# A change to a kernel

A Trainium2 kernel in raw Bass. Each change is traced through the code before it is run; then its result is given, and at the end why.

## The inputs

From the reference program:

~~~python
D_MODEL = 1024
BATCH = 1
SEQ = 512
DEPTH = 2
EPS = 1e-6
CHUNK = 64
HEAD_DIM = 128
HG_HEADS = D_MODEL // 2 // HEAD_DIM
HG_DK = HEAD_DIM
HG_DV = HEAD_DIM
HG_W = HG_HEADS * HG_DK
RET_HEADS = D_MODEL // 2 // HEAD_DIM
RET_DK = HEAD_DIM
RET_DV = HEAD_DIM
RET_W = RET_HEADS * RET_DK
EVEN_SPLITS = (HG_W, HG_W, HG_HEADS * HG_DV, HG_HEADS * HG_DV,
               RET_W, RET_W, RET_HEADS * RET_DV, RET_HEADS * RET_DV)
EVEN_MIX_W = HG_HEADS * HG_DV + RET_HEADS * RET_DV
GLA_HEADS = 4
GLA_K_W = D_MODEL // 2
GLA_V_W = D_MODEL
GLA_DK = GLA_K_W // GLA_HEADS
GLA_DV = GLA_V_W // GLA_HEADS
GLA_RANK = 16
GLA_GATE_NORM = 16.0
ODD_SPLITS = (GLA_K_W, GLA_K_W, GLA_V_W, GLA_V_W, GLA_RANK)
N_EXPERTS = 16
N_GROUPS = 4
EXPERTS_PER_GROUP = N_EXPERTS // N_GROUPS
TOP_K = 2
D_EXPERT = D_MODEL // 2
ROPE_BASE = 10000.0
N_EVEN = (DEPTH + 1) // 2
N_ODD = DEPTH // 2
kernel_name = "hybrid_hgrn2_retnet_gla_grouped_moe_adaln"
_drawn_inputs = setup_inputs
def setup_inputs(seed: int = 0) -> dict:
    key = jax.random.key(seed)
    ks = jax.random.split(key, 24)
    nrm = jax.random.normal
    D = D_MODEL
    return {
        "x": nrm(ks[0], (BATCH, SEQ, D), jnp.float32),
        "c": nrm(ks[1], (BATCH, D), jnp.float32),
        "w_ada": nrm(ks[2], (DEPTH, D, 6 * D), jnp.float32) * (0.5 * D ** -0.5),
        "b_ada": nrm(ks[3], (DEPTH, 6 * D), jnp.float32) * 0.02,
        "norm_mix_w": 1.0 + 0.05 * nrm(ks[4], (DEPTH, D), jnp.float32),
        "norm_ffn_w": 1.0 + 0.05 * nrm(ks[5], (DEPTH, D), jnp.float32),
        "w_in_even": nrm(ks[6], (N_EVEN, D, sum(EVEN_SPLITS)), jnp.float32) * D ** -0.5,
        "hg_lb_logits": 0.1 * nrm(ks[7], (DEPTH + 1, HG_W), jnp.float32),
        "hg_norm_w": 1.0 + 0.05 * nrm(ks[8], (N_EVEN, HG_HEADS * HG_DV), jnp.float32),
        "ret_norm_w": 1.0 + 0.05 * nrm(ks[9], (N_EVEN, RET_HEADS * RET_DV), jnp.float32),
        "w_out_even": nrm(ks[10], (N_EVEN, EVEN_MIX_W, D), jnp.float32) * EVEN_MIX_W ** -0.5,
        "w_in_odd": nrm(ks[11], (N_ODD, D, sum(ODD_SPLITS)), jnp.float32) * D ** -0.5,
        "w_gla_a2": nrm(ks[12], (N_ODD, GLA_RANK, GLA_K_W), jnp.float32) * GLA_RANK ** -0.5,
        "b_gla_a2": 0.02 * nrm(ks[13], (N_ODD, GLA_K_W), jnp.float32),
        "gla_norm_w": 1.0 + 0.05 * nrm(ks[14], (N_ODD, GLA_V_W), jnp.float32),
        "w_out_odd": nrm(ks[15], (N_ODD, GLA_V_W, D), jnp.float32) * GLA_V_W ** -0.5,
        "w_router": nrm(ks[16], (D, N_EXPERTS), jnp.float32) * D ** -0.5,
        "b_router": 0.01 * nrm(ks[17], (N_EXPERTS,), jnp.float32),
        "w_gate": nrm(ks[18], (DEPTH, N_EXPERTS, D, D_EXPERT), jnp.float32) * D ** -0.5,
        "w_up": nrm(ks[19], (DEPTH, N_EXPERTS, D, D_EXPERT), jnp.float32) * D ** -0.5,
        "w_down": nrm(ks[20], (DEPTH, N_EXPERTS, D_EXPERT, D), jnp.float32) * D_EXPERT ** -0.5,
        "final_norm_w": 1.0 + 0.05 * nrm(ks[21], (D,), jnp.float32),
    }
def setup_inputs(seed=0):
    import zlib
    import numpy as np
    out = dict(_drawn_inputs(seed))
    spreads = {}
    factors = {'hg_lb_logits': 25.04, 'b_gla_a2': 8.0, 'gla_norm_w': 2.93}
    for name, (base, spread) in spreads.items():
        noise = np.random.default_rng([zlib.crc32(name.encode()), seed]).standard_normal(out[name].shape)
        drawn = base * np.exp(spread * noise) if base else spread * noise
        out[name] = __import__('jax').numpy.asarray(drawn.astype(out[name].dtype))
    for name, factor in factors.items():
        out[name] = (out[name] * factor).astype(out[name].dtype)
    return out
~~~

## The kernel

This version passes the check below. Parts that the changes do not touch are left out, as marked.

~~~python
from contextlib import ExitStack
import numpy as np
import concourse.bass as bass
from concourse import mybir
F32 = mybir.dt.float32
U32 = mybir.dt.uint32
U8 = mybir.dt.uint8
ALU = mybir.AluOpType
ACT = mybir.ActivationFunctionType
AX = mybir.AxisListType.X
P = 128
D = 1024
S = 512
DEPTH = 2
EPS = 1e-6
NT = S // P
KD = D // P
# ... lines 18 to 20 left out
E = 16
# ... lines 22 to 32 left out
CONST_WIDTHS = [("ident", 128), ("select", 24), ("eps", 1), ("ones", 128), ("tri", 128), ("scanmask", 512),
                ("cos", 512), ("sin", 512),
                ("gamrow", 4 * 128), ("decay", 4 * 128), ("kdecay", 4), ("tokid", 4), ("iota_e", 16),
# ... lines 36 to 41 left out
NFIRST = CONST_AT["eps"][1]
# ... lines 43 to 46 left out
def constants():
# ... lines 48 to 69 left out
    put("tokid", p[:, None] + P * np.arange(NT)[None, :])
# ... lines 71 to 74 left out
    put("eps", EPS)
    put("select", (np.arange(24) == 12)[None, :])
    s = p[:, None]
    tt = p[None, :]
# ... lines 79 to 82 left out
def core_slots(kinds):
# ... lines 84 to 86 left out
    for i, h in enumerate(heads):
        nxt = heads[i + 1] if i + 1 < len(heads) else None
        p = prep(heads[i + 2]) if i + 2 < len(heads) else []
        out.append([("C", *h)] + ([("A", *nxt)] if nxt else []))
        out.append(p[0:1] + ([("B", *nxt)] if nxt else []) + [("D", *h)] + ([("B2", *nxt)] if nxt else []) +
# ... lines 92 to 94 left out
    kind, what, h = step
# ... lines 96 to 102 left out
def schedule():
    phases = []
    for kinds, names, ada in ((("ret", "hg"), ("rq", "rk", "rv", "hi", "hf", "hq", "rg", "hg", "wo0", "wo1"), True),
                              (("gla",), ("gq", "gk", "gv0", "gv1", "gg0", "gg1", "wo0", "wo1"), False)):
        st = []
        nxt = [0]
        if ada:
# ... lines 110 to 121 stand in the diff
            for step in core.pop(0):
                st.append(step)
                done.add(step)
        for name in names:
            if name == "wo0":
                assert not core
                st.append(("gb", 0 if ada else 2))
            for g in range(4):
# ... lines 130 to 132 left out
                st.append(("proj", name, g))
                done.add((name, g))
                if name == "gq":
                    st += [[("low", 0)], [("lowz", 0), ("lowz", 1)], [("lowz", 2), ("lowz", 3)], []][g]
                if name == "wo0" and g == 0:
                    st.append(("gb", 1 if ada else 3))
                if core and all(n in done for step in core[0] for n in needs(step)):
                    pop()
                if ada and g == 2 and name == "wo1":
                    st += [("adacol", 2 * NADA - 2), ("adacol", 2 * NADA - 1), ("adaT", 2)]
                if ada and (g % 2 == 1 if name not in ("rq", "wo1") else g < 2):
                    a = nxt[0]
                    nxt[0] += 1
                    if a - 2 >= 4:
                        st.append(("adacol", a - 2))
                        if a - 2 == sum(ADA_GROUPS[:2]) - 1:
                            st.append(("adaT", 1))
                    if a < 2 * NADA:
                        st.append(("ada", a))
# ... lines 152 to 158 stand in the diff
                if name == names[-3] and g == 2:
                    while core:
                        pop()
# ... lines 162 to 168 stand in the diff
    seen = {}
    out = []
    for st in phases:
        ph = []
        for step in st:
            kind = step[0]
            ph.append((step, seen.get(kind, 0)))
            seen[kind] = seen.get(kind, 0) + 1
        out.append(ph)
# ... lines 178 to 189 left out
def ring_units(phases):
    out = []
    for layer, st in enumerate(phases):
        units = []
        for step in st:
            u = ("ada", step[1]) if step[0] == "ada" else ("w", step[1]) if step[0] == "proj" else None
            if u and u not in units:
                units.append(u)
        out.append(units)
# ... lines 199 to 202 left out
    def add(self, ins):
        ins.then_inc(self.sem, 1)
        self.n += 1
    def wait(self):
        self.eng.wait_ge(self.sem, self.n)
    def link(self, ins):
        self.add(ins)
        self.wait()
# ... lines 211 to 213 left out
def trunk(nc, x, c, w_ada, b_ada, norm_mix_w, norm_ffn_w, w_in_even, hg_lb_logits, hg_norm_w, ret_norm_w,
# ... lines 215 to 219 left out
    with ExitStack() as ctx:
# ... lines 221 to 224 left out
        def dram(name, shape, dt=F32):
            return nc.dram_tensor(name, shape, dt, kind="Internal").ap()
        ring = sb("ring", [P, 6, UNIT])
        X = sb("X", [P, NT, D])
        HT = sb("HT", [P, KD, S])
        OT = sb("OT", [P, KD, S])
# ... lines 231 to 237 left out
        AM = sb("AM", [P, 4, KD])
        WR = sb("WR", [P, KD, E])
        BR = sb("BR", [P, E])
        cact = sb("cact", [P, KD])
        lb = sb("lb", [P, 3, 4])
        lbs = sb("lbs", [P, 4, 4])
        stat = sb("stat", [P, 4, NT])
        smal = sb("smal", [P, 2, 4, NCH])
        PS = ctx.enter_context(nc.psum_tensor("PS", [P, 8, 512], F32))
        def K(name):
            a, b = CONST_AT[name]
            return C[:, a:b]
# ... lines 250 to 296 left out
        HOT = [mx(16).rearrange("p (i n) -> p i n", i=NT), mx(17).rearrange("p (i n) -> p i n", i=NT)]
        COUNT = mx(15)[:, 0:P]
# ... lines 299 to 305 left out
        RT = MX[:, 20 * 512:24 * 512].rearrange("p (n i e) -> p n i e", n=32, i=NT)
# ... lines 307 to 315 left out
        cur = sb("cur", [P, 2], U32)
# ... lines 317 to 323 left out
        rows_in = sem("rows_in")
# ... lines 325 to 350 left out
        hot_ready = sem("hot_ready")
        first_ids = sem("first_ids")
        first_rows = sem("first_rows")
# ... lines 354 to 356 left out
        hT_dve = sem("hT_dve")
# ... lines 358 to 397 left out
        for l in range(DEPTH):
# ... lines 399 to 401 left out
            m.append({n: sem(f"{n}{l}") for n in names})
# ... lines 403 to 414 left out
        def unit_source(layer, key):
# ... lines 416 to 420 left out
                col = int(name[2])
            else:
# ... lines 423 to 428 stand in the diff
            last = None
            for step, n in phases[layer]:
                if key[0] == "ada" and step == ("ada", key[1]):
                    last = (ada_acc, n + 1) if n >= ADA_GROUPS[0] else (ada_col, n + 1)
# ... lines 433 to 437 left out
                  ("gateB", w_gate, D, 1, 3), ("upB", w_up, D, 1, 4), ("downB", w_down, DE, 1, 5)]
        @block.sync
# ... lines 440 to 452 stand in the diff
                            sp.wait_ge(x_tile, 2 * NT)
                            sp.dma_start(WT, w_in_odd[0, :, 6 * 512:6 * 512 + GLA_RANK].rearrange("(k p) n -> p k n", p=P)
                                         ).then_inc(tail_in, 16)
                            sp.dma_start(A2, w_gla_a2[0]).then_inc(tail_in, 16)
                    if n >= 4:
                        sp.wait_ge(*used_after(l, units[l][n - 4]))
                    elif l == 1:
# ... lines 460 to 463 left out
                        v = keep(sp, regs[8], v)
                        sp.wait_ge(s_, v)
                    s, _v = unit_slot(l, key)
                    sp.dma_start(slot[s], unit_source(l, key)).then_inc(unit_in[l][s], 16)
                for name, w, rows, b, s in EXPERT:
                    if s < 4:
                        n = [k for k in range(len(units[l])) if k % 4 == s][-1]
                        sp.wait_ge(*used_after(l, units[l][n]))
                    else:
                        sp.wait_ge(o_stored, LAST_CORE[l])
                        sp.wait_ge(ada_stored, len(ADA_GROUPS))
                    view = slot_down[s] if rows == DE else slot[s]
                    sp.dma_start(view, expert_rows(w, l, b, rows)).then_inc(m[l][name], 16)
                sp.wait_ge(ctrl_ready, l + 1)
                last_pair = sp.value_load(ctrl[0:1, 0:1], min_val=E // 2 - 1, max_val=(E + MAXOVER) // 2 - 1)
                odd = sp.value_load(ctrl[0:1, 1:2], min_val=0, max_val=1)
                odd_reg = sp.alloc_register(f"sp_odd{l}")
                sp.reg_mov(odd_reg, odd)
                if l == 1:
                    sp.wait_ge(gb_ready, 3)
                    sp.dma_start(FW, final_norm_w.rearrange("(o n) -> o n", o=1).to_broadcast([P, D])).then_inc(fw_in, 16)
                def weights(i0, b):
                    expert = sp.value_load(ctrl[0:1, bass.ds(i0 * 2 + (4 + b), 1)], min_val=0, max_val=E - 1)
                    vals = [keep(sp, regs[3 * b], i0 * 2 + (b + 1)), keep(sp, regs[3 * b + 1], i0 * 4 + (2 * b + 2))]
                    for (name, w, rows, _, s), (done, v) in zip(
# ... lines 489 to 491 left out
                        sp.wait_ge(done, v)
                        view = slot_down[s] if rows == DE else slot[s]
                        sp.dma_start(view, src).then_inc(m[l][name], 16)
                with sp.Fori(0, last_pair) as i0:
                    for b in range(2):
                        weights(i0, b)
                with sp.If_ne(odd_reg, 0):
                    weights(last_pair, 0)
        @block.gpsimd
        def _(pool):
# ... lines 502 to 509 left out
            for l in range(DEPTH):
                ml = m[l]
                pool.wait_ge(consts_in, 32)
                for b in range(2):
                    pool.dma_start(start_dram[l, b], K("tokid")[:, 0:1]
                                   ).then_inc(ml["y_storedA" if b == 0 else "y_storedB"], 16)
                def gather(b):
                    pool.indirect_dma_start(G[b], None, xn_dram[l],
# ... lines 518 to 526 stand in the diff
                for i in range(NT):
                    for k in range(2):
                        pool.indirect_dma_start(list_dram[l], bass.IndirectOffsetOnAxis(ap=places[:, k, i:i + 1], axis=0),
# ... lines 530 to 537 left out
                def one_list(i, b):
# ... lines 539 to 545 left out
                    nc.gpsimd.tensor_copy(cur[:, b:b + 1], lists[:, bass.ds(r_col, 1)]).then_inc(ml["cur_set"], 1)
                    pool.wait_ge(lists_in, 16 * (l + 1))
                    pool.wait_ge(ml["cur_set"], r_cur)
                    gather(b)
# ... lines 550 to 573 left out
        def _(act):
# ... lines 575 to 578 left out
            act.dma_start(rows1[0:96, :], rv(b_ada, P)).then_inc(rows_in, 16)
            act.dma_start(rows1[96:112, :], rv(norm_mix_w, P)).then_inc(rows_in, 16)
            act.dma_start(rows1[112:128, :], rv(norm_ffn_w, P)).then_inc(rows_in, 16)
            at_ = 0
            for t in (c, hg_lb_logits, hg_norm_w, ret_norm_w, b_gla_a2, gla_norm_w):
                r = t.shape[0] * t.shape[1] // P
                act.dma_start(rows2[at_:at_ + r, :], rv(t, P)).then_inc(rows_in, 16)
# ... lines 586 to 589 left out
            a(lb[:, :, :], lb[:, :, :], ACT.Exp).then_inc(lbexp_ready, 1)
            def row_norm(n, i):
# ... lines 592 to 595 left out
                me.link(a(JUNK, X[:, i, :], ACT.Square, accum_out=stat[:, 0, i:i + 1]))
                a(stat[:, 1, i:i + 1], stat[:, 0, i:i + 1], ACT.Sqrt, bias=K("eps"), scale=1.0 / D).then_inc(root_ready, 1)
            def to_hT(n, i):
                shift = (n // 2) * 48 + (n % 2) * 24
                if n % 2:
                    act.wait_ge(xn_ready, NT * n + i + 1)
# ... lines 602 to 609 stand in the diff
                act.wait_ge(gb_psum, n + 1)
                GB = GBM if n % 2 == 0 else GBE
                for half in range(2):
# ... lines 613 to 616 left out
            for l in range(DEPTH):
                for (kind, *arg), n in phases[l]:
                    if kind == "st":
                        row_norm(*arg)
                        if tuple(arg) == (0, NT - 1):
# ... lines 622 to 624 left out
                            act.dma_start(BR[:, :], b_router.rearrange("(o n) -> o n", o=1).to_broadcast([P, E])).then_inc(cols_in, 16)
                    elif kind == "ht":
# ... lines 627 to 636 left out
                    elif kind == "lowz":
                        act.wait_ge(low_biased, arg[0] + 1)
                        me.link(a(EB[0], EB[0], ACT.Abs))
                        me.link(a(EB[0], EB[0], ACT.Exp, scale=-1.0))
                        a(EB[0], EB[0], ACT.Ln, bias=1.0).then_inc(low_ln, 1)
                    elif kind == "proj":
                        name, g = arg
                        bank = PS[:, n % 2, :]
                        if name in ("rq", "rk"):
# ... lines 646 to 650 left out
                            me.add(a(dst[:, g, :], bank, ACT.Copy))
                            me.add(a(SW[64:128, :], bank[0:64, :], ACT.Copy))
                            a(SW[0:64, :], bank[64:128, :], ACT.Copy).then_inc(taken[n % 2], 1)
                        elif name in ("hf", "hq"):
                            act.wait_ge(proj_done, n + 1)
                            a((FH if name == "hf" else QH)[:, g, :], bank, ACT.Sigmoid).then_inc(taken[n % 2], 1)
                        elif name in GATES:
                            act.wait_ge(proj_done, n + 1)
                            a(bank, bank, ACT.Silu).then_inc(gate_silu, 1)
                        elif name in ("gq", "gk"):
                            act.wait_ge(proj_done, n + 1)
                            a((QG if name == "gq" else KG)[:, g, :], bank, ACT.Copy).then_inc(taken[n % 2], 1)
# ... lines 663 to 666 left out
                    elif kind == "prep1" and arg[0] != "ret":
# ... lines 668 to 672 left out
                        me.add(a(EB[b], F[:, h, :], ACT.Exp))
                        for r in (1, 2, 3):
                            me.add(a(smal[:, b, r, :], smal[:, b, 0 if r == 1 else r, :], ACT.Exp))
                        me.wait()
                        a(F[:, h, :], F[:, h, :], ACT.Exp, scale=-1.0).then_inc(exp_ready, 1)
                    elif kind == "A":
# ... lines 679 to 681 left out
                        if what == "ret":
                            a(KTS, ps, ACT.Copy, scale=K("kdecay")[:, h:h + 1]).then_inc(keys_copied, 1)
# ... lines 684 to 693 left out
                    elif kind == "D":
# ... lines 695 to 697 left out
                        me.link(a(RR, PS[:, 2, :], ACT.Ln, bias=K("eps"), scale=1.0 / dv))
                        a(RR, RR, ACT.Exp, scale=-0.5).then_inc(o_rstd, 1)
                    elif kind == "gb":
# ... lines 701 to 706 stand in the diff
                a(RT[:, 0, :, :], RT[:, 0, :, :], ACT.Exp).then_inc(logits_exp, 1)
                regs = [act.alloc_register(f"act{l}_r{k}") for k in range(4)]
                act.wait_ge(ctrl_ready, l + 1)
# ... lines 710 to 714 left out
                def rows_out(b, v):
                    act.wait_ge(ml["rowsT_done"], v)
                    for k in range(4):
                        ins = a(GT[b][:, k, :], PS[:, 0, k * P:(k + 1) * P], ACT.Identity,
# ... lines 719 to 731 left out
                          ACT.Copy).then_inc(ml["prodT_copied"], 1)
                with act.Fori(0, pairs) as i:
                    for b in range(2):
# ... lines 735 to 740 stand in the diff
                        to_hT(n_ + 1, i - 2)
                if l == 0:
                    to_hT(n_ + 1, NT - 2)
# ... lines 744 to 752 left out
        def _(dve):
            me = Chain(dve, dve_step)
            v = nc.vector
            tt, ts, stt = v.tensor_tensor, v.tensor_scalar, v.scalar_tensor_tensor
# ... lines 757 to 762 left out
            tt(lb[:, :, :], L, lbs[:, 1:2, :].to_broadcast([P, 3, 4]), ALU.subtract).then_inc(lbmax_ready, 1)
# ... lines 764 to 768 left out
            me.link(ts(lbs[:, 1, :], lbs[:, 0, :], -1.0, 1.0, ALU.mult, ALU.add))
            me.link(v.memset(CZ, 0.0))
            dve.wait_ge(c_ready, 1)
            v.tensor_copy(CZ[:, :, 3:4], cact[:, :].unsqueeze(2)).then_inc(cz_ready, 1)
            n_core = 0
            def modulation_scale(n):
                base = (n // 2) * 48 + (n % 2) * 24
                w = VC[:, 96 + 16 * (n % 2) + KD * (n // 2):][:, 0:KD]
                stt(AM[:, n, :], MOD[:, base + KD:base + 2 * KD], 1.0, w, ALU.add, ALU.mult).then_inc(am_ready, 1)
            def to_hT(n, i):
# ... lines 779 to 785 stand in the diff
            def row_norm(n, i):
                dve.wait_ge(root_ready, NT * n + i + 1)
                me.link(v.reciprocal(stat[:, 3, i:i + 1], stat[:, 1, i:i + 1]))
                ts(XN[n % 2][:, i, :], X[:, i, :], stat[:, 3, i:i + 1], None, ALU.mult).then_inc(xn_ready, 1)
            def final_norm(i):
                dve.wait_ge(root_ready, NT * 4 + i + 1)
                me.link(v.reciprocal(stat[:, 3, i:i + 1], stat[:, 1, i:i + 1]))
                stt(XN[0][:, i, :], X[:, i, :], stat[:, 3, i:i + 1], FW, ALU.mult, ALU.mult).then_inc(fin_ready, 1)
            def gate_diagonals(n):
                gate = (n // 2) * 48 + (n % 2) * 24 + 16
                DG = DGM if n % 2 == 0 else DGE
                for j in range(KD):
                    ins = ts(DG[:, j * P:(j + 1) * P], ident, MOD[:, gate + j:gate + j + 1], None, ALU.mult)
                    if j < KD - 1:
                        me.add(ins)
                ins.then_inc(diag_ready, 1)
            def decays(F, h, b):
                me.link(v.tensor_tensor_scan(BB, K("scanmask"), F[:, h, :], 0.0, ALU.mult, ALU.add))
                B3 = BB.rearrange("p (c n) -> p c n", c=NCH)
                mid = B3[:, :, CHUNK // 2 - 1:CHUNK // 2]
                me.add(v.tensor_copy(smal[:, b, 0, :].unsqueeze(2), mid))
                me.link(v.tensor_copy(smal[:, b, 3, :].unsqueeze(2), B3[:, :, CHUNK - 1:CHUNK]))
                me.add(tt(smal[:, b, 2, :], smal[:, b, 3, :], smal[:, b, 0, :], ALU.subtract))
                tt(F[:, h, :].rearrange("p (c n) -> p c n", c=NCH), B3, mid.to_broadcast([P, NCH, CHUNK]),
                   ALU.subtract).then_inc(mid_ready, 1)
            def decayed(F, K_, Q, b, qscale):
                c3 = lambda t: t.rearrange("p (c n) -> p c n", c=NCH)
                me.add(stt(Q, Q, qscale, EB[b], ALU.mult, ALU.mult))
                me.link(tt(K_, K_, F, ALU.mult))
                me.add(tt(c3(EB[b]), c3(Q), smal[:, b, 1, :].unsqueeze(2).to_broadcast([P, NCH, CHUNK]), ALU.mult))
                tt(c3(F), c3(K_), smal[:, b, 2, :].unsqueeze(2).to_broadcast([P, NCH, CHUNK]),
# ... lines 817 to 819 left out
            for l in range(DEPTH):
# ... lines 821 to 826 left out
                for (kind, *arg), n in phases[l]:
                    if kind == "ht":
# ... lines 829 to 832 left out
                    elif kind == "st":
# ... lines 834 to 839 left out
                    elif kind == "ada":
# ... lines 841 to 845 left out
                        k0 = KD // 2 if a_ < ADA_GROUPS[0] else 0
                        for k in range(k0, KD):
                            if k == k0:
                                ins = ts(ACC[a_ % 2], slot[s][:, k, :], cact[:, k:k + 1], None, ALU.mult)
                            else:
                                ins = stt(ACC[a_ % 2], slot[s][:, k, :], cact[:, k:k + 1], ACC[a_ % 2], ALU.mult, ALU.add)
                            if k < KD - 1:
# ... lines 853 to 863 left out
                    elif kind == "lowz":
# ... lines 865 to 869 left out
                        ts(EB[0], z, bias, None, ALU.add).then_inc(low_biased, 1)
# ... lines 871 to 873 left out
                    elif kind == "proj":
                        name, g = arg
                        bank = PS[:, n % 2, :]
# ... lines 877 to 882 left out
                        elif name in ("rv", "hi", "gv0", "gv1"):
# ... lines 884 to 886 left out
                            v.tensor_copy(dst[name], bank).then_inc(taken[n % 2], 1)
# ... lines 888 to 895 left out
                        elif name in ("wo0", "wo1"):
# ... lines 897 to 903 left out
                            tt(JT, bank, GBM[:, u * 512:u * 512 + 512], ALU.mult).then_inc(taken[n % 2], 1)
# ... lines 905 to 911 left out
                    elif kind == "prepF":
# ... lines 913 to 917 left out
                        elif what == "hg":
# ... lines 919 to 922 left out
                            ts(KB[n % 2], F, -1.0, 1.0, ALU.mult, ALU.add).then_inc(f_ready, 1)
# ... lines 924 to 958 left out
                    elif kind in ("B", "B2"):
# ... lines 960 to 970 left out
                        for j, c_ in enumerate(cs):
# ... lines 972 to 975 left out
                            else:
                                dec = float(gamma[h]) if what == "ret" else smal[:, b, 3, c_:c_ + 1]
                                ins = stt(ST[:, c_ + 1, :], ST[:, c_, :], dec, u_, ALU.mult, ALU.add)
# ... lines 979 to 996 left out
                bc = lambda s_: s_.unsqueeze(2).to_broadcast([P, NT, E])
                LG, PR, SEL, TMP, OH1, OH2, SLE, MM, RK = (t(k) for k in range(9))
# ... lines 999 to 1009 left out
                me.link(tt(SEL, PR, BR[:, :].unsqueeze(1).to_broadcast([P, NT, E]), ALU.add))
# ... lines 1011 to 1017 left out
                bg = lambda s_: s_.unsqueeze(2).to_broadcast([P, NT, GROUPS])
                me.link(tt(gi(GEQ), gi(GSC), bg(sm_(2)), ALU.is_ge))
                me.link(stt(gi(GEQ), gi(GEQ), -BIG, K("iota_g_big").unsqueeze(1).to_broadcast([P, NT, GROUPS]),
                            ALU.mult, ALU.add))
                me.link(red(sm_(3), gi(GEQ), ALU.min))
                me.link(tt(gi(GSC), gi(GEQ), bg(sm_(3)), ALU.is_equal))
                me.link(ts(GPN, GSC, -1.0, 1e30, ALU.add, ALU.mult))
                b16 = lambda ap: ap.unsqueeze(2).to_broadcast([P, NT * GROUPS, EPG])
                me.link(tt(g16(SEL), g16(SEL), b16(GSC), ALU.mult))
                me.link(tt(g16(SEL), g16(SEL), b16(GPN), ALU.add))
                def pick(OH, s_):
                    me.link(red(sm_(s_), SEL, ALU.max))
                    me.link(tt(TMP, SEL, bc(sm_(s_)), ALU.is_ge))
                    me.link(stt(TMP, TMP, -BIG, K("iota_e_big").unsqueeze(1).to_broadcast([P, NT, E]), ALU.mult, ALU.add))
                    me.link(red(sm_(s_), TMP, ALU.min))
                    me.link(tt(OH, TMP, bc(sm_(s_)), ALU.is_equal))
                pick(OH1, 4)
                me.link(stt(SEL, OH1, -3e38, SEL, ALU.mult, ALU.add))
                pick(OH2, 5)
                tt(MM, OH1, OH2, ALU.add).then_inc(picks_ready, 1)
                for OH, o_ in ((OH1, 6), (OH2, 7)):
                    me.link(tt(TMP, PR, OH, ALU.mult))
                    me.link(red(sm_(o_), TMP, ALU.add))
                me.link(tt(sm_(8), sm_(6), sm_(7), ALU.add))
                me.link(v.reciprocal(sm_(9), sm_(8)))
                me.add(tt(sm_(6), sm_(6), sm_(9), ALU.mult))
# ... lines 1044 to 1062 stand in the diff
                me.link(tt(cmp8, rowt[:, 2:3, :].to_broadcast([P, MAXOVER, E]),
                           K("iota_j").unsqueeze(2).to_broadcast([P, MAXOVER, E]), ALU.is_le))
                over = ctrlf[:, 2 + E:2 + E + MAXOVER]
                me.link(red(over, cmp8, ALU.add))
                me.link(ts(over, over, float(E - 1), None, ALU.min))
                total = rowt[:, 2, E - 1:E]
                for k in range(2, MAXOVER, 2):
                    me.link(stt(ctrlf[:, 0:1], total, float(k), ctrlf[:, 0:1], ALU.is_ge, ALU.add))
# ... lines 1071 to 1078 stand in the diff
                me.link(ts(TMP, RK, float(P), None, ALU.is_ge))
                me.link(tt(TMP, TMP, rowt[:, 3:4, :].to_broadcast([P, NT, E]), ALU.mult))
                me.link(tt(SLE, TMP, RK, ALU.add))
                me.link(stt(SLE, K("iota_e").unsqueeze(1).to_broadcast([P, NT, E]), float(P), SLE, ALU.mult, ALU.add))
                for OH, k in ((OH1, 0), (OH2, 1)):
                    me.link(tt(TMP, SLE, OH, ALU.mult))
                    me.link(red(sm_(10 + k), TMP, ALU.add))
                both = small[:, 10:12, :]
                nlist = small[:, 2:4, :]
                me.link(ts(nlist, both, 0.5 - P / 2, 1.0 / P, ALU.add, ALU.mult))
                me.link(ts(nlist, nlist, ROUND, None, ALU.add))
                me.link(ts(nlist, nlist, -ROUND, None, ALU.add))
                me.link(ts(nlist, nlist, float(1 - P * NLIST), None, ALU.mult))
                me.add(v.tensor_copy(slots[:, :, :], both))
                stt(places[:, :, :], both, float(NLIST), nlist, ALU.mult, ALU.add).then_inc(slots_ready, 1)
# ... lines 1094 to 1100 left out
                def rows_out(b, val):
                    dve.wait_ge(ml["rowsT_done"], val)
                    for k in range(4, KD):
                        ins = ts(GT[b][:, k, :], PS[:, 1, (k - 4) * P:(k - 3) * P], AM[:, n_, k:k + 1],
# ... lines 1105 to 1133 left out
                for i in range(NT):
                    for k in range(2):
                        dve.wait_ge(yg_in[2 * i + k], 16 * (l + 1))
                        ins = stt(X[:, i, :], YG[i][k], sm_(6 + k)[:, i:i + 1], X[:, i, :], ALU.mult, ALU.add)
# ... lines 1138 to 1155 left out
        def _(pe):
            mm = nc.tensor.matmul
            pe.wait_ge(firsts_in, 16)
            pe.wait_ge(rows_in, 16 * 9)
# ... lines 1160 to 1162 left out
            def to_hT(n, i):
# ... lines 1164 to 1167 left out
                elif n % 2:
                    if i == 0:
                        pe.wait_ge(gb_ready, n + 1)
                    else:
                        pe.wait_ge(o_rstd, LAST_CORE[n // 2])
                        pe.wait_ge(keys_copied, LAST_CORE[n // 2])
                for k in range(KD):
                    ins = nc.tensor.transpose(PS[:, hT_bank(i) + k // 4, (k % 4) * P:(k % 4 + 1) * P],
                                              XN[n % 2][:, i, k * P:(k + 1) * P], ident)
                ins.then_inc(hT_psum, 1)
            def hT_complete(n, i):
                pe.wait_ge(hT_act, NT * n + i + 1)
                pe.wait_ge(hT_dve, NT * n + i + 1)
            def gate_rows(n):
# ... lines 1182 to 1186 left out
                for half in range(2):
                    ins = mm(PS[:, 4 + half, :], ones, DG[:, half * 512:half * 512 + 512], start=True, stop=True)
                ins.then_inc(gb_psum, 1)
# ... lines 1190 to 1197 stand in the diff
                        n_, i = arg
                        hT_complete(n_, i)
                        pe.wait_ge(cols_in, 32)
                        for k in range(KD):
                            ins = mm(PS[0:E, 6, i * P:(i + 1) * P], WR[:, k, :], HT[:, k, i * P:(i + 1) * P],
                                     start=k == 0, stop=k == KD - 1)
                        if i == NT - 1:
                            ins.then_inc(logitsT_done, 1)
                    elif kind == "adacol":
# ... lines 1207 to 1211 left out
                        if g_ == 0:
# ... lines 1213 to 1215 left out
                            for k in range(KD // 2):
                                mm(PS[0:count, 7, :], CZ[:, k, 3 - r:3 - r + count], slot[s][:, k, :],
                                   start=r == 0 and k == 0, stop=False, skip_group_check=True)
                        pe.wait_ge(ada_acc, a_ + 1)
                        mm(PS[0:count, 7, :], K("select")[:, 12 - r:12 - r + count], ACC[a_ % 2],
# ... lines 1221 to 1229 left out
                    elif kind == "low":
                        pe.wait_ge(tail_in, 32)
                        for k in range(KD):
                            ins = mm(PS[0:GLA_RANK, 7, :], WT[:, k, :], HT[:, k, :], start=k == 0, stop=k == KD - 1)
                        ins.then_inc(low_done, 1)
                    elif kind == "lowz":
# ... lines 1236 to 1239 left out
                        mm(PS[:, 4 + h % 2, :], A2[:, h * P:(h + 1) * P], GA, start=True, stop=True).then_inc(low_z, 1)
                    elif kind == "proj":
                        name, g = arg
                        bank = PS[:, n % 2, :]
# ... lines 1244 to 1252 left out
                        for k in range(KD):
                            if name[0:2] == "wo":
                                lhs, rhs = OT[:, k, g * P:(g + 1) * P], slot[s][:, k, :]
                            elif name in ("rv", "hi", "gv0", "gv1"):
                                lhs, rhs = HT[:, k, g * P:(g + 1) * P], slot[s][:, k, :]
                            else:
                                lhs, rhs = slot[s][:, k, g * P:(g + 1) * P], HT[:, k, :]
                            ins = mm(bank, lhs, rhs, start=k == 0, stop=k == KD - 1)
# ... lines 1261 to 1281 left out
                    elif kind in ("B", "B2"):
# ... lines 1283 to 1295 left out
                        for c_ in FILLS[what][f]:
# ... lines 1297 to 1301 left out
                            ins = mm(PS[:, bank_, col:col + width], keys[:, i, :],
                                     V[:, i, h * width:(h + 1) * width], start=True, stop=True)
                        ins.then_inc(u_done, 1)
                    elif kind == "C":
# ... lines 1306 to 1317 left out
                        for d in range(width // P):
                            o_ = PS[:, 6 + d, :]
                            for i in range(NT):
                                sl = slice(i * P, (i + 1) * P)
                                mm(o_[:, sl], V[:, i, h * width + d * P:h * width + (d + 1) * P], mask[:, sl],
                                   start=i == 0, stop=False, skip_group_check=True)
                            for c_ in range(1, S // step_):
                                sl = slice(c_ * step_, (c_ + 1) * step_)
                                ins = mm(o_[:, sl], ST[:, c_, d * P:(d + 1) * P], EB[n % 2][:, sl], start=False,
                                         stop=c_ == S // step_ - 1, skip_group_check=True)
                        ins.then_inc(o_done, 1)
                    elif kind == "D":
# ... lines 1330 to 1335 left out
                        for d in range(nh):
                            ins = mm(PS[:, 2, :], ones, SQ[:, d, :], start=d == 0, stop=d == nh - 1)
# ... lines 1338 to 1347 left out
                MM = RT[:, 7, :, :]
                mm(PS[:, 3, 0:NT * E].rearrange("p (i e) -> p i e", i=NT), K("tri"), MM, start=True, stop=False,
                   skip_group_check=True)
                for j in range(NT):
                    rest = NT - j
                    ins = mm(PS[:, 3, (j + 1) * E:(NT + 1) * E].rearrange("p (i e) -> p i e", i=rest), ones,
# ... lines 1354 to 1364 stand in the diff
                odd_reg = pe.alloc_register(f"pe_odd{l}")
                pe.reg_mov(odd_reg, odd)
                regs = [pe.alloc_register(f"pe{l}_r{k}") for k in range(4)]
                def rows_in_T(b):
                    for k in range(KD):
                        ins = nc.tensor.transpose(PS[:, k // 4, (k % 4) * P:(k % 4 + 1) * P],
                                                  G[b][:, k * P:(k + 1) * P], ident)
                        if k % 4 == 3:
                            ins.then_inc(ml["rowsT_done"], 1)
# ... lines 1374 to 1380 stand in the diff
                    i2 = keep(pe, regs[1], i * 2)
                    i4 = keep(pe, regs[2], i * 4)
                    gate, up, down = slot[3 * b], slot[3 * b + 1], slot_down[3 * b + 2]
# ... lines 1384 to 1387 left out
                    for k in range(KD):
                        ins = mm(PS[:, 2, :], GT[b][:, k, :], gate[:, k, :], start=k == 0, stop=k == KD - 1)
# ... lines 1390 to 1400 left out
                    for k in range(KD):
                        ins = mm(PS[:, 3, 0:256], GT[b][:, k, :], up[:, k, 0:256], start=k == 0, stop=k == KD - 1)
                    ins.then_inc(ml["up_done"], 1)
                    for k in range(KD):
# ... lines 1405 to 1407 left out
                        ins = mm(PS[:, 4, 0:256], GT[b][:, k, :], up[:, k, 256:512], start=k == 0, stop=k == KD - 1)
# ... lines 1409 to 1411 left out
                    for f in range(KE):
# ... lines 1413 to 1417 left out
                        for h_ in range(2):
                            ins = mm(PS[:, 6 + h_, :], AT[:, f, :], down[:, f, h_ * 512:h_ * 512 + 512],
# ... lines 1420 to 1433 left out
def kernel(**inputs):
# ... lines 1435 to 1439 left out
    for name, a in [(n, inputs[n]) for n in _INS] + [("consts", table), ("cmask", mask)]:
        a = np.ascontiguousarray(a)
        arrays[f"in_{name}"] = a
        args.append(nc.dram_tensor(f"in_{name}", a.shape, mybir.dt.from_np(a.dtype), kind="ExternalInput").ap())
    args.append(nc.dram_tensor("out_0", (1, S, D), F32, kind="ExternalOutput").ap())
# ... lines 1445 to 1447 left out
~~~

## The check

Each version is built for the chip and then run in the instruction-level simulator with its race detector on. The run must end, and the outputs must be finite and agree with the reference within bounds. A version can fail by a data race, a semaphore race, a deadlock, NaN or inf, wrong values, a read of memory that it has not written, or a refusal by the build. The simulator fills memory that was never written with NaN and refuses most reads of bytes that still belong to an earlier tile.

## Change 1, to the kernel above

~~~diff
--- before.py
+++ after.py
@@ -110,12 +110,17 @@
             for a in range(4):
                 st.append(("ada", a))
                 st.append(("adacol", a))
-                if a == 1:
-                    st += [("st", 0, i) for i in range(NT)]
+                if a >= 1:
+                    st += [("st", 0, i) for i in ([], [0, 1], [2, 3], [])[a]]
+                if a == 2:
+                    st += [("tr", 0, 0), ("tr", 0, 1)]
             st.append(("adaT", 0))
             nxt[0] = 4
             st.append(("am", 0))
-            st += [("ht", 0, i) for i in range(NT)]
+            for i in range(NT):
+                if i >= 2:
+                    st.append(("tr", 0, i))
+                st.append(("ht", 0, i))
         core = core_slots(kinds)
         done = set()
         def pop():
@@ -152,7 +157,7 @@
                 if name == "wo1":
                     n = 3 - 2 * ada
                     if g >= 1:
-                        st.append(("ht", n, g - 1))
+                        st += [("tr", n, g - 1), ("ht", n, g - 1)]
                     if g >= 2:
                         st.append(("logits", n, g - 2))
                     st.append(("st", n, g))
@@ -162,7 +167,7 @@
                     st.append(("diag", 0 if ada else 2))
                     st += [("diag", 1 if ada else 3), ("am", 1 if ada else 3)]
         n = 3 - 2 * ada
-        st += [("logits", n, NT - 2), ("ht", n, NT - 1), ("logits", n, NT - 1)]
+        st += [("logits", n, NT - 2), ("tr", n, NT - 1), ("ht", n, NT - 1), ("logits", n, NT - 1)]
         phases.append(st)
     return phases
 def number(phases):
@@ -423,6 +428,7 @@
                 w = (w_in_even if layer == 0 else w_in_odd)[0]
                 col = W_COLS[name]
             return w[:, col * 512:col * 512 + 512].rearrange("(k p) n -> p k n", p=P)
+        ACT_TILES = [4, 4, 6, 4]
         def hT_bank(i):
             return 4 if i % 2 == 0 else 2
         def used_after(layer, key):
@@ -440,13 +446,14 @@
         def _(sp):
             regs = [sp.alloc_register(f"sp_r{k}") for k in range(9)]
             last_pair = odd = None
-            sp.wait_ge(rows_in, 16 * 9)
             for l in range(DEPTH):
                 order = list(range(len(units[l]))) if l == 0 else [3, 0, 1, 2] + list(range(4, len(units[l])))
                 for n in order:
                     key = units[l][n]
                     if n == 2 and l == 1:
                         sp.wait_ge(x_tile, 2 * NT)
+                    if n == 1 and l == 0:
+                        sp.wait_ge(rows_in, 16 * 9)
                     if n == 2 and l == 0:
                         sp.dma_start(X[:, :, :], x[0].rearrange("(t p) d -> p t d", p=P)).then_inc(x_in, 16)
                     if n == 4 and l == 1:
@@ -518,9 +525,9 @@
                                             bass.IndirectOffsetOnAxis(ap=cur[:, b:b + 1], axis=0)
                                             ).then_inc(ml["rows_gatheredA" if b == 0 else "rows_gatheredB"], 16)
                 pool.wait_ge(xn_stored, 16 * NT * (l + 1))
-                pool.wait_ge(first_rows, l + 1)
-                gather(0)
-                gather(1)
+                for b in range(2):
+                    pool.wait_ge(first_rows, 2 * l + b + 1)
+                    gather(b)
                 pool.wait_ge(lists_zeroed, 16 * (DEPTH + MAXOVER))
                 pool.wait_ge(slots_ready, l + 1)
                 tok = K("tokid")
@@ -602,8 +609,8 @@
                     act.dma_start(xn_dram[n // 2][i * P:(i + 1) * P, :], XN[1][:, i, :]).then_inc(xn_stored, 16)
                 act.wait_ge(am_ready, n + 1)
                 act.wait_ge(hT_psum, NT * n + i + 1)
-                for k in range(4):
-                    ins = a(HT[:, k, i * P:(i + 1) * P], PS[:, hT_bank(i), k * P:(k + 1) * P], ACT.Identity,
+                for k in range(ACT_TILES[n]):
+                    ins = a(HT[:, k, i * P:(i + 1) * P], PS[:, hT_bank(i) + k // 4, k % 4 * P:(k % 4 + 1) * P], ACT.Identity,
                             bias=MOD[:, shift + k:shift + k + 1], scale=AM[:, n, k:k + 1])
                 ins.then_inc(hT_act, 1)
             def gate_rows(n):
@@ -701,6 +708,7 @@
                         gate_rows(arg[0])
                 n_ = 2 * l + 1
                 ml = m[l]
+                a(stat[:, 2, 0:1], K("eps"), ACT.Exp)
                 act.wait_ge(logitsT_done, l + 1)
                 a(LT, PS[0:E, 6, :], ACT.Copy).then_inc(logitsT_copied, 1)
                 act.wait_ge(logits_shifted, l + 1)
@@ -735,6 +743,7 @@
                         one_list(i, b)
                 with act.If_ne(odd_reg, 0):
                     one_list(pairs, 0)
+                a(stat[:, 2, 1:2], K("eps"), ACT.Sqrt)
                 for i in range(NT):
                     row_norm(n_ + 1, i)
                     if l == 0 and i >= 2:
@@ -779,7 +788,7 @@
                 shift = (n // 2) * 48 + (n % 2) * 24
                 dve.wait_ge(am_ready, n + 1)
                 dve.wait_ge(hT_psum, NT * n + i + 1)
-                for k in range(4, KD):
+                for k in range(ACT_TILES[n], KD):
                     ins = ts(HT[:, k, i * P:(i + 1) * P], PS[:, hT_bank(i) + 1, (k - 4) * P:(k - 3) * P],
                              AM[:, n, k:k + 1], MOD[:, shift + k:shift + k + 1], ALU.mult, ALU.add)
                 ins.then_inc(hT_dve, 1)
@@ -1044,19 +1053,18 @@
                 me.add(tt(sm_(7), sm_(7), sm_(9), ALU.mult))
                 me.link(v.tensor_tensor_scan(COUNT, ones, ones, 0.0, ALU.mult, ALU.add))
                 dve.wait_ge(ranks_done, l + 1)
+                me.link(stt(TMP, PS[:, 3, 0:NT * E].rearrange("p (i e) -> p i e", i=NT), 1.0, MM, ALU.add, ALU.mult))
+                for e in range(2):
+                    tt(HOT[e], TMP[:, :, e:e + 1].to_broadcast([P, NT, P]),
+                       COUNT.unsqueeze(1).to_broadcast([P, NT, P]), ALU.is_equal).then_inc(hot_ready, 1)
                 me.add(v.tensor_copy(rowt[:, 0, :], PS[:, 3, NT * E:NT * E + E]))
                 me.link(v.tensor_copy(RK, PS[:, 3, 0:NT * E].rearrange("p (i e) -> p i e", i=NT)))
-                me.link(stt(TMP, RK, 1.0, MM, ALU.add, ALU.mult))
-                for e in range(2):
-                    ins = tt(HOT[e], TMP[:, :, e:e + 1].to_broadcast([P, NT, P]),
-                             COUNT.unsqueeze(1).to_broadcast([P, NT, P]), ALU.is_equal)
-                    if e == 0:
-                        me.add(ins)
-                ins.then_inc(hot_ready, 1)
                 me.link(ts(rowt[:, 1, :], rowt[:, 0, :], float(P), None, ALU.is_gt))
                 me.link(stt(rowt[:, 1, :], rowt[:, 0, :], float(2 * P), rowt[:, 1, :], ALU.is_gt, ALU.add))
                 me.link(stt(rowt[:, 1, :], rowt[:, 0, :], float(3 * P), rowt[:, 1, :], ALU.is_gt, ALU.add))
                 me.link(v.tensor_tensor_scan(rowt[:, 2, :], ones[:, 0:E], rowt[:, 1, :], 0.0, ALU.mult, ALU.add))
+                dve.wait_ge(first_ids, 2 * l + 1)
+                v.tensor_copy(cur[:, 0:1], PS[:, 2, 0:1]).then_inc(first_rows, 1)
                 me.link(v.memset(ctrlf[:, :], 0.0))
                 me.link(v.tensor_copy(ctrlf[:, 2:2 + E], K("iota_e")))
                 cmp8 = RT[:, 10:12, :, :].rearrange("p a i e -> p (a i) e")
@@ -1071,8 +1079,8 @@
                 me.link(stt(ctrlf[:, 1:2], ctrlf[:, 0:1], -2.0, total, ALU.mult, ALU.add))
                 me.link(ts(ctrlf[:, 0:1], ctrlf[:, 0:1], float(E // 2 - 1), None, ALU.add))
                 v.tensor_copy(ctrl[:, :], ctrlf[:, :]).then_inc(ctrl_ready, 1)
-                dve.wait_ge(first_ids, l + 1)
-                v.tensor_copy(cur[:, :], PS[:, 2, 0:2]).then_inc(first_rows, 1)
+                dve.wait_ge(first_ids, 2 * l + 2)
+                v.tensor_copy(cur[:, 1:2], PS[:, 6, 0:1]).then_inc(first_rows, 1)
                 me.link(tt(rowt[:, 3, :], rowt[:, 2, :], rowt[:, 1, :], ALU.subtract))
                 me.link(tt(rowt[:, 3, :], rowt[:, 3, :], K("iota_e"), ALU.subtract))
                 me.link(ts(rowt[:, 3, :], rowt[:, 3, :], float(E - 1), float(P), ALU.add, ALU.mult))
@@ -1190,8 +1198,9 @@
             sums, scores = 0, 0
             for l in range(DEPTH):
                 for (kind, *arg), n in phases[l]:
-                    if kind == "ht":
+                    if kind == "tr":
                         to_hT(*arg)
+                    elif kind == "ht":
                         if tuple(arg) == (0, NT - 1):
                             hT_complete(*arg)
                     elif kind == "logits":
@@ -1354,11 +1363,12 @@
                              RT[:, 7, j:j + 1, :].to_broadcast([P, rest, E]), start=False, stop=j == NT - 1,
                              skip_group_check=True)
                 ins.then_inc(ranks_done, 1)
-                pe.wait_ge(hot_ready, l + 1)
                 for e in range(2):
+                    pe.wait_ge(hot_ready, 2 * l + e + 1)
                     for i in range(NT):
-                        ins = mm(PS[:, 2, e:e + 1], HOT[e][:, i, :], K("tokid")[:, i:i + 1], start=i == 0, stop=i == NT - 1)
-                ins.then_inc(first_ids, 1)
+                        ins = mm(PS[:, 2 + 4 * e, 0:1], HOT[e][:, i, :], K("tokid")[:, i:i + 1],
+                                 start=i == 0, stop=i == NT - 1)
+                    ins.then_inc(first_ids, 1)
                 pe.wait_ge(ctrl_ready, l + 1)
                 pairs = pe.value_load(ctrl[0:1, 0:1], min_val=E // 2 - 1, max_val=(E + MAXOVER) // 2 - 1) + 1
                 odd = pe.value_load(ctrl[0:1, 1:2], min_val=0, max_val=1)
@@ -1374,7 +1384,7 @@
                 pe.wait_ge(ml["rows_gatheredA"], 16)
                 rows_in_T(0)
                 pe.wait_ge(slots_ready, l + 1)
-                pe.wait_ge(first_rows, l + 1)
+                pe.wait_ge(first_rows, 2 * l + 2)
                 pe.wait_ge(gb_ready, n_ + 1)
                 def one_list(i, b):
                     i1 = keep(pe, regs[0], i * 16 + 16)
~~~

### Trace

1. Hunks in order.
 - Schedule: new step `("tr", n, i)`; `st` 0,1 after `ada` 1 and `st` 2,3 after `ada` 2; `tr` (0,0),(0,1) hoisted before `adaT` 0.
 - wo1 steps and tail: `tr` is placed directly before `ht`.
 - `ACT_TILES = [4, 4, 6, 4]`.
 - SP: the `rows_in` wait moves from before unit 0 to before unit 1.
 - Pool: `first_rows` waits become 2l+1 and 2l+2, one per gather.
 - ACT `to_hT`: tiles 0..ACT_TILES[n]-1, bank `hT_bank(i) + k // 4`.
 - ACT: dummy Exp into `stat[:, 2, 0:1]`, dummy Sqrt into `stat[:, 2, 1:2]`.
 - DVE `to_hT`: tiles from ACT_TILES[n].
 - DVE routing: HOT is built straight from PSUM bank 3, `hot_ready` increments twice per layer, and `cur` columns are copied separately from banks 2 and 6.
 - PE: `tr` issues the transposes. First ids go to bank 2 (e=0) and bank 6 (e=1), with `first_ids` twice per layer and a final wait for `first_rows` 2l+2.

2. Schedule, layer 0. The list reads ada0, adacol0, ada1, adacol1, st0, st1, ada2, adacol2, st2, st3, tr0, tr1, ada3, adacol3, adaT0, am0, ht0, ht1, tr2, ht2, tr3, ht3. Can PE block at tr2 on an evacuation that needs something PE issues later? Evacuation of i=0 needs `am_ready` 1 and `hT_psum` 1. The modulation comes from adaT0, which PE issues before tr2, and `hT_psum` 1 comes from tr0. Nothing later on PE is needed. tr0 needs XN tile 0, made by DVE in st0 after ACT's root, and neither depends on PE's later steps.

3. Banks of the hoisted transposes: i=0 writes 4 and 5, i=1 writes 2 and 3. `adacol` accumulates in `PS[0:count, 7, :]`, a different bank, so its open group is not cleared. The adaT bank is in omitted lines and stays unjudged. PE's entry waits in `to_hT` (lines 1164 to 1167) are also partly omitted.

4. The `hT_psum` sequence: values are NT*n+i+1. The order of `tr` is 0,1,2,3 for n=0, and for n=1 and 3 it is g-1 = 0,1,2 and then 3. ACT and DVE run `ht` in that same order. PE's `ht` keeps `hT_complete(0, 3)`, waiting for 4 on both semaphores, so projections read a full HT. The counter in `seen` is per kind, and `proj`, `ada` and `lowz` numbers do not move.

5. SP. Does anything need rows before unit 0 is loaded? Unit 0's source is `w_ada` into `slot[0]`. PE has its own `pe.wait_ge(rows_in, 16 * 9)`. ACT issues the nine row DMAs at its start without relying on SP, so the moved wait is always met. X is issued at n==2, before unit 2. st2 and st3 moved later only, so they lose nothing.

6. Routing on DVE. COUNT is linked before `ranks_done`. `stt(TMP, PS[:, 3, ...], 1.0, MM, ...)` has one PSUM input and one SBUF input, which is legal, and gives (rank+1)*MM as the RK form did. It is linked, so both HOT instructions see TMP. With l=0, e=0 raises `hot_ready` to 1 and e=1 to 2; PE waits 1 then 2. With l=1 it waits 3 then 4. The increments all come from the one DVE queue, a strict FIFO, so value 1 can only mean HOT[0].

7. Is TMP overwritten while HOT[1] still reads it? The next visible TMP write is `ts(TMP, RK, float(P), ...)`, after `dve.wait_ge(first_ids, 2 * l + 2)`. That increment follows PE's wait for `hot_ready` 2l+2, so both HOT writes have completed. The block between uses rowt, ctrlf and cmp8 (RT slots 10, 11), with RK linked before use.

8. Bank use there. PE writes bank 2 for e=0 while DVE reads bank 3: distinct. DVE reads `PS[:, 2, 0:1]` after `first_ids` 2l+1 while PE writes bank 6 for e=1: distinct, since 2 + 4*1 = 6. The old reader of bank 6 is ACT's LT copy, ahead of `logitsT_copied` and the whole logits, exp and picks chain that leads to `ranks_done`. Each new group starts with start=True; the earlier logits in bank 6 are consumed. Later, the gate matmul in bank 2 and the down matmul in bank 6 follow PE's `first_rows` 2l+2 wait, so both DVE reads are done.

9. Cycle check: DVE waits `first_ids` 2l+1 before `ctrl_ready`, and PE raises it before its own `ctrl_ready` wait. The `first_ids` 2l+2 increment also precedes that PE wait. No circle.

10. Pool. gather(0) reads `cur[:, 0:1]` after 2l+1; DVE may write `cur[:, 1:2]` meanwhile, which is other bytes. gather(1) waits 2l+2. In layer 1 these are 3 and 4. gather(0) now starts sooner and writes G[0], whose placement is omitted; an alias with buffers still live in routing cannot be shown.

11. ACT dummies. `K("eps")` is a valid SBUF column. Visible users of stat are rows 0, 1 and 3, so row 2 is not read in printed lines. Both instructions are legal Exp and Sqrt forms on [P,1].

12. ACT_TILES[2] = 6. For n=2, i=0, ACT reads bank 4 for k=0..3 and bank 5 columns 0..255 for k=4,5. DVE reads bank 5 columns 256..511 for k=6,7. For i=1 the shared bank is 3. HT outputs are disjoint: 0..5 and 6..7. MOD and AM indices reach 48+5 and 5, in range. Values are right and all eight tiles are covered.

13. Are those reads ordered? DVE waits `am_ready` and `hT_psum`; ACT waits the same two. No line makes one wait for the other. The Trainium skill's PSUM page says that two engines in one bank and quadrant at once collide, reads included. No bytes are written, so there is no ordinary read/write race. ACT handles four bank-4 tiles first while DVE has only two short ones. With a common start, by the ScalarE and VectorE timings, DVE leaves bank 5 before ACT's fifth tile. If DVE arrives late, they can overlap. This is an open exposure whose result depends on whether unordered read pairs count as a conflict.

14. Evacuation before reuse: `hT_act` is on ACT's last tile (k=5) and `hT_dve` on k=7, so a waiter for both covers both banks. The full PE entry waits are omitted, although `hT_complete` shows both being awaited.

15. Weighing: the routing split, renumbered semaphores and schedule close on printed lines. The riskiest new access is ACT's read of bank `hT_bank(i) + 1` at n=2 beside DVE's read there. Data hazards close through `ACT_TILES[n]` bounding both loops and the common `hT_psum` wait; bank exclusivity is closed by no line, only by likely timing. A pass is somewhat likelier, with a bank conflict the chief alternative.

Verdict before the run: it passes the check (chance of passing: 60 in 100).

### Result

The version failed with a data race.

~~~text
PsumBankConflict: PSUM bank conflict (core 0): Activation READ(PS) and the earlier DVE READ(PS) both use PSUM bank 5, partitions 0-31, and nothing orders them: the earlier instruction is DVE instruction #649 and engine Activation is only synchronized with DVE instructions through #645.
Prior Instruction I-3158 : DVE TensorScalarPtr out=[dt.float32@HT_set+3584:[[4096, 128], [1, 128]]] in=[dt.float32@PS_set+2944:[[4096, 128], [1, 128]], dt.float32@AM_set+23:[[32, 128], [1, 1]], dt.float32@MOD_set+55:[[96, 128], [1, 1]]] op0=AluOpType.mult reverse0=False op1=AluOpType.add reverse1=False apply_transpose=False is_tensor_scalar_addr=False is_scalar_tensor_tensor=False is_tensor_tensor_scan=False negate_second_output=False  update:S[hT_dve]++1
Current Instruction I-1594 : ACT Activation out=[dt.float32@HT_set+2048:[[4096, 128], [1, 128]]] in=[dt.float32@PS_set+2560:[[4096, 128], [1, 128]], dt.float32@MOD_set+52:[[96, 128], [1, 1]], dt.float32@AM_set+20:[[32, 128], [1, 1]], 0] func=ActivationFunctionType.Identity 
~~~

## Trying a fix

Step 13 found it: the Activation read at PS+2560 (bank 5, `k` = 4) and DVE #649 at PS+2944 (bank 5, `k` = 7) are unordered at `n` = 2, since `ACT_TILES[2]` is 6. ACT must await `hT_dve` before its fifth tile; `i` odd does likewise in bank 3.

~~~diff
--- before.py
+++ after.py
@@ -611,4 +611,6 @@
                 act.wait_ge(hT_psum, NT * n + i + 1)
                 for k in range(ACT_TILES[n]):
+                    if k == 4:
+                        act.wait_ge(hT_dve, NT * n + i + 1)
                     ins = a(HT[:, k, i * P:(i + 1) * P], PS[:, hT_bank(i) + k // 4, k % 4 * P:(k % 4 + 1) * P], ACT.Identity,
                             bias=MOD[:, shift + k:shift + k + 1], scale=AM[:, n, k:k + 1])
~~~

DVE raises `hT_dve` with its last tile, so ACT enters the shared bank only after DVE's reads; `hT_act` still follows tile 5. The new risk is a circular wait, if DVE needed `root_ready` for tile 3 before its tile 0. The message shows DVE finishing tile 0 before ACT's `k` = 4 read, which precedes that root, so this circle is absent. The later DVE order and PE's entry waits are left out and likely match; a hidden layer 1 fault remains possible. Chance of passing: 86 in 100.

The patched version passed the check.

The run confirms that ordering ACT's fifth tile after `hT_dve` clears the conflict and closes no circular wait; the patched version was not run on a chip. The patch cures the fault and keeps `ACT_TILES[2]` at 6, giving up the overlap of ACT's k=4,5 with DVE's k=6,7. "DVE finishing tile 0" reads too much: the message says only that DVE's read was earlier. That is still enough against the circle named, since ACT's `k` = 4 read comes before its root for tile 3. The words on DVE's later order and PE's entry waits are a guess at left-out lines. "ACT must await" is also too strong: DVE could instead wait for `hT_act` before k=6, which was not run. It would have to replace the patch's wait, because with both waits each engine would wait for the other.

## Why change 1 failed

The deciding rule is on the Trainium skill's PSUM page: two engines must not access one bank and quadrant together, reads against reads included. The check enforces it as an ordering requirement. Before the change the engine split at k=4 was also the bank boundary, so no wait between the two readers was needed.

On a chip the hazard is real. The skill page reports error 1004 and mostly wrong data when such reads overlap. Whether these short reads do overlap was not run.

The trace in hindsight. Steps 12 and 13 found the exact place. Step 13 then let likely timing stand in for an order: "DVE leaves bank 5 before ACT's fifth tile". It also left open "whether unordered read pairs count as a conflict", although it had just cited the rule that reads are included, and the result counts a PSUM bank conflict as a data race.

Step 15 said that bank exclusivity is closed by no line, yet forecast a pass. The two `to_hT` bodies, with the same pair of waits and a shared `hT_bank(i) + 1`, do not by themselves order the two readers. An estimate of durations orders nothing when DVE's start can lag.

The patched version leaves the routing lines of steps 6 to 9 as they were and passes with them.

To carry over. When tiles of a PSUM result are moved from one evacuating engine to another, recompute the bank and the quadrants each engine reads for every tile. If the two engines now share a bank in the same quadrant, look for a wait, or a chain of waits, that orders the two readers, and accept no timing estimate in its place.
